# A change to a kernel

A Trainium2 kernel in raw Bass. Each change is traced through the code before it is run; then its result is given, and at the end why.

## The inputs

From the reference program:

~~~python
D_MODEL = 1024
BATCH = 1
SEQ = 128
DEPTH = 1
DEC_BATCH = 1
DEC_SEQ = 1024
PAST_LEN = 128
GRID_W = 64
RWKV_HEADS = 8
RWKV_HEAD_DIM = 64
RWKV_WIDTH = RWKV_HEADS * RWKV_HEAD_DIM
DECAY_LORA = 64
ICLR_LORA = 64
GATE_LORA = 128
N_DIRS = 2
FOURIER_GROUPS = 4
FOURIER_GROUP_DIM = 128
FOURIER_WIDTH = FOURIER_GROUPS * FOURIER_GROUP_DIM
N_BRANCHES = 2
D_FF = 2816
N_MOD = 9
NORM_EPS = 1e-6
GN_EPS = 64e-5
OFF_WD = 3 * RWKV_WIDTH
OFF_AD = OFF_WD + N_DIRS * DECAY_LORA
OFF_GD = OFF_AD + N_DIRS * ICLR_LORA
OFF_F = OFF_GD + GATE_LORA
OFF_GATE = OFF_F + FOURIER_WIDTH
PROJ_W = OFF_GATE + N_BRANCHES * D_MODEL
kernel_name = "hybrid_rwkv7_fnet_macaron_diffusion_step"
_drawn_inputs = setup_inputs
def setup_inputs(seed: int = 0) -> dict:
    key = jax.random.key(seed)
    ks = iter(jax.random.split(key, 40))
    nrm = lambda shape, s: jax.random.normal(next(ks), shape, jnp.float32) * s
    L, D = DEPTH, D_MODEL
    st_shape = (DEC_BATCH, DEPTH, RWKV_HEADS, RWKV_HEAD_DIM, RWKV_HEAD_DIM)
    conv = nrm((L, 3, 3 * RWKV_WIDTH), 0.2)
    conv = conv.at[:, 1].add(1.0)
    return {
        "x_prompt": nrm((BATCH, SEQ, D), 1.0),
        "x_sample": nrm((DEC_BATCH, DEC_SEQ, D), 1.0),
        "state_rwkv_fwd": nrm(st_shape, 0.5),
        "state_rwkv_bwd": nrm(st_shape, 0.5),
        "c": nrm((DEC_BATCH, D), 1.0),
        "c_ctx": nrm((D,), 1.0),
        "ada_w": nrm((L, D, N_MOD * D), 0.5 * D ** -0.5),
        "ada_b": nrm((L, N_MOD * D), 0.01),
        "norm_w": 1.0 + nrm((L, 3, D), 0.02),
        "ffn1_w13": nrm((L, D, 2 * D_FF), D ** -0.5),
        "ffn1_w2": nrm((L, D_FF, D), D_FF ** -0.5),
        "ffn2_w13": nrm((L, D, 2 * D_FF), D ** -0.5),
        "ffn2_w2": nrm((L, D_FF, D), D_FF ** -0.5),
        "w_in": nrm((L, D, PROJ_W), D ** -0.5),
        "gate_b": nrm((L, N_BRANCHES, D), 0.1),
        "conv_rkv": conv,
        "w0": nrm((L, N_DIRS, RWKV_WIDTH), 2.0) - 2.0,
        "w_up": nrm((L, N_DIRS, DECAY_LORA, RWKV_WIDTH), 0.5 * DECAY_LORA ** -0.5),
        "a0": nrm((L, N_DIRS, RWKV_WIDTH), 0.5),
        "a_up": nrm((L, N_DIRS, ICLR_LORA, RWKV_WIDTH), 0.5 * ICLR_LORA ** -0.5),
        "g_up": nrm((L, GATE_LORA, RWKV_WIDTH), GATE_LORA ** -0.5),
        "k_k": 0.85 + nrm((L, RWKV_WIDTH), 0.1),
        "k_a": 1.0 + nrm((L, RWKV_WIDTH), 0.1),
        "r_k": nrm((L, RWKV_HEADS, RWKV_HEAD_DIM), 0.1),
        "lnx_w": 1.0 + nrm((L, RWKV_WIDTH), 0.02),
        "lnx_b": nrm((L, RWKV_WIDTH), 0.02),
        "w_o_rwkv": nrm((L, RWKV_WIDTH, D), RWKV_WIDTH ** -0.5),
        "w_fourier": nrm((L, FOURIER_WIDTH, D), FOURIER_WIDTH ** -0.5),
        "w_out": nrm((L, D, D), D ** -0.5),
        "final_norm": 1.0 + nrm((D,), 0.02),
    }
def setup_inputs(seed=0):
    import zlib
    import numpy as np
    out = dict(_drawn_inputs(seed))
    spreads = {}
    factors = {'state_rwkv_fwd': 8.0,
     'state_rwkv_bwd': 8.0,
     'gate_b': 7.455,
     'lnx_w': 8.0,
     'lnx_b': 8.0,
     'final_norm': 2.932}
    for name, (base, spread) in spreads.items():
        noise = np.random.default_rng([zlib.crc32(name.encode()), seed]).standard_normal(out[name].shape)
        drawn = base * np.exp(spread * noise) if base else spread * noise
        out[name] = __import__('jax').numpy.asarray(drawn.astype(out[name].dtype))
    for name, factor in factors.items():
        out[name] = (out[name] * factor).astype(out[name].dtype)
    return out
~~~

## The kernel

This version passes the check below. Parts that the changes do not touch are left out, as marked.

~~~python
from contextlib import ExitStack, contextmanager
import numpy as np
import concourse.bass as bass
from concourse import mybir
ALU = mybir.AluOpType
ACT = mybir.ActivationFunctionType
F32 = mybir.dt.float32
F32R = mybir.dt.float32r
P = 128
D = 1024
KT = D // P
T_CTX = 128
T_LAT = 1024
T = T_CTX + T_LAT
CH = 384
NC = T // CH
F_TILES = 2816 // P
HEADS, HD = 8, 64
W = HEADS * HD
CT = W // P
CK = 64
FG, FD = 4, 128
LORA = 64
NTT = T // P
# ... lines 25 to 28 left out
J_WD, J_AD, J_GD, J_F, J_GATE = 12, 13, 14, 15, 19
J_END = 35
# ... lines 31 to 42 left out
class Kit:
# ... lines 44 to 50 left out
        self.gate = self.resident("gate", [P, 3, KT, 2])
        self.ones = self.resident("ones", [P, P])
        self.eps = self.resident("eps", [P, 2])
# ... lines 54 to 56 left out
    def sem(self, name):
        s = self.nc.alloc_semaphore(name)
        self.stage_sems.append(s)
        return s
# ... lines 61 to 66 left out
    def col(self, name, i=0, n=1):
        a = PACK[name][0]
        return self.vec[:, a + i:a + i + n]
# ... lines 70 to 98 left out
class Roots:
    SQ = 3
    def __init__(self, kit, ctx, tag, prev, banks, n_inv):
        self.kit, self.nc, self.prev, self.banks, self.n_inv = kit, kit.nc, prev, banks, n_inv
        buf = lambda name, shape: ctx.enter_context(kit.nc.sbuf_tensor(f"{name}_{tag}", shape, F32))
# ... lines 104 to 114 left out
    def square(self, eng, owner, c, i):
# ... lines 116 to 136 left out
    def root(self, act, c):
        act.wait_ge(self.stat_done, KT * (c + 1))
        self.nc.scalar.activation(self.inv[:, c % self.n_inv], self.kit.banks[self.banks[c]][:, 0:CH], ACT.Sqrt,
                                  scale=1.0 / D, bias=self.kit.eps[:, 0:1]).then_inc(self.rms_ready, 1)
    def reciprocal(self, dve, c):
        inv = self.inv[:, c % self.n_inv]
        dve.wait_ge(self.rms_ready, c + 1)
        self.nc.vector.reciprocal(inv, inv).then_inc(self.inv_ready, 1)
        dve.wait_ge(self.inv_ready, c + 1)
class Following(Roots):
    opens = False
    def __init__(self, kit, ctx, n, h_hi, h_lo, prev, banks):
        super().__init__(kit, ctx, f"n{n}", prev, banks, 2)
        self.n, self.h_hi, self.h_lo = n, h_hi, h_lo
        buf = lambda name, shape: ctx.enter_context(kit.nc.sbuf_tensor(f"{name}_n{n}", shape, F32))
# ... lines 152 to 154 left out
        self.xn_ready, self.hi_ready = kit.sem(f"xn_ready_n{n}"), kit.sem(f"hi_ready_n{n}")
        self.full_ready = [kit.sem(f"full_ready_{o}_n{n}") for o in ("act", "pool")]
        self.h_ready = [kit.sem(f"h_ready_{o}_n{n}") for o in ("pool", "dve")]
    def wait_ready(self, pe, c):
        for odd in range(2):
            pe.wait_ge(self.h_ready[odd], KT // 2 * (c + 1))
    def affine(self, c, k, cond):
        return (self.kit.scale[:, self.n, k, cond:cond + 1], self.kit.mod[:, 3 * self.n, k, cond:cond + 1])
    def full_free(self, eng, m):
        if m >= DEEP:
            eng.wait_ge(self.h_ready[(m - DEEP) % 2], (m - DEEP) // 2 + 1)
    def scaled(self, dve, m):
# ... lines 167 to 170 left out
        self.nc.vector.tensor_tensor(self.xn[m % DEEP], self.at(self.kit.x, k, c), self.inv[:, c % 2], ALU.mult)\
            .then_inc(self.xn_ready, 1)
    def low(self, eng, m):
# ... lines 174 to 180 stand in the diff
        for d in range(4):
            add(1, d)
# ... lines 183 to 186 left out
        self.reciprocal(dve, 0)
# ... lines 188 to 194 left out
        self.low(dve, 1)
        self.scaled(dve, 4)
        self.scaled(dve, 5)
        self.low(dve, 3)
# ... lines 199 to 201 left out
        self.low(dve, 5)
        self.scaled(dve, 7)
# ... lines 204 to 218 stand in the diff
        act.wait_ge(self.xn_ready, m + 1)
        for cond, a, b in segments(c):
            scale, shift = self.affine(c, k, cond)
# ... lines 222 to 224 left out
        if m % 2 == 0:
            self.full_free(act, m)
            for cond, a, b in segments(c):
                scale, shift = self.affine(c, k, cond)
# ... lines 229 to 231 left out
    def scalar(self, act, first_high):
# ... lines 233 to 251 left out
        for m in range(KT, NC * KT):
            if m == KT + 3:
                act.wait_ge(self.xn_ready, KT)
                self.root(act, 2)
            self.high(act, m)
    def odd_full(self, pool, m):
        c, k = divmod(m, KT)
        pool.wait_ge(self.xn_ready, m + 1)
        self.full_free(pool, m)
        for cond, a, b in segments(c):
            ins = self.nc.gpsimd.tensor_scalar(self.full[m % DEEP][:, a:b], self.xn[m % DEEP][:, a:b],
                                               *self.affine(c, k, cond), ALU.mult, ALU.add)
        ins.then_inc(self.full_ready[1], 1)
    def pool(self, pool):
        for i in range(4):
            self.square(pool, 1, 0, i)
        for i in range(3):
            self.square(pool, 1, 1, i)
# ... lines 270 to 276 stand in the diff
            if m in (3, 5, 6, 7):
                self.square(pool, 1, 2, (3, 5, 6, 7).index(m))
    def tensor(self, pe):
        self.stats(pe, 2)
class Opening:
# ... lines 282 to 288 left out
    def __init__(self, kit, ctx, scratch, tag):
        nc = kit.nc
        self.nc = nc
        with ExitStack() as before:
            self.first = before.enter_context(nc.sbuf_tensor("ada_first", [P, 2, 4, 2, D], F32))
# ... lines 294 to 298 left out
        self.kit, self.n, self.h_hi, self.h_lo = kit, 0, h_hi, h_lo
        buf = lambda name, shape: scratch.enter_context(nc.sbuf_tensor(f"{name}_n0", shape, F32))
# ... lines 301 to 309 left out
        (self.stat_done, self.rms_ready, self.inv_ready, self.xn_ready, self.hi_ready, self.full_ready,
         self.h_ready) = (kit.sem(f"{s}_n0") for s in (
# ... lines 312 to 316 left out
        self.S = {q: kit.sem(q) for q in names}
# ... lines 318 to 335 left out
        kit = self.kit
# ... lines 337 to 412 left out
    def scalar(self, act, split_weights):
        nc, kit, S = self.nc, self.kit, self.S
# ... lines 415 to 421 left out
        def root(c):
# ... lines 423 to 444 left out
        nc, kit, S = self.nc, self.kit, self.S
# ... lines 446 to 479 left out
        S = self.S
# ... lines 481 to 502 left out
        nc, kit = self.nc, self.kit
# ... lines 504 to 509 left out
        kit = self.kit
# ... lines 511 to 524 left out
    def vector(self, dve, split_weights):
        nc, kit, S = self.nc, self.kit, self.S
        def low(m):
            c, k = divmod(m, KT)
            dve.wait_ge(self.hi_ready, m + 1)
            dve.wait_ge(self.full_ready, m + 1)
            nc.vector.tensor_tensor(self.at(self.h_lo, k, c), self.full[m % DEEP],
                                    self.at(self.h_hi, k, c).bitcast(F32), ALU.subtract).then_inc(self.h_ready, 1)
# ... lines 533 to 556 left out
def hidden_stage(kit, tag, tiles, ku, w_up, w_down, norm, moving, combine, gate, prev=None, after=None):
# ... lines 558 to 571 left out
    part = Part()
    part.tiles, part.pairs, part.up_done, part.x_added, part.g_ready, part.w_ready = \
        tiles, pairs, up_done, x_added, g_ready, w_ready
    with ExitStack() as ctx:
        buf = lambda name, shape, dt=F32: ctx.enter_context(nc.sbuf_tensor(f"{name}_{tag}", shape, dt))
# ... lines 577 to 652 left out
        def scalar(act):
            def high(q, f, slot, pair, first):
# ... lines 655 to 661 left out
            def step(i, par, c, early, last):
# ... lines 663 to 697 left out
        def low(dve, q, f, slot):
            dve.wait_ge(w_hi_ready[q], f + 1)
            nc.vector.tensor_tensor(wlo[q][:, slot], raw_of(q, slot), whi[q][:, slot].bitcast(F32),
                                    ALU.subtract).then_inc(w_ready[q], 1)
# ... lines 702 to 706 left out
        def vector(dve):
# ... lines 708 to 715 left out
            def step(i, par, c, early, last):
# ... lines 717 to 878 left out
def ffn(kit, tag, n, w13, w2, prev=None):
# ... lines 880 to 890 left out
        self.ident, self.pair_ones = self.squares[:, 0], self.squares[:, 1]
# ... lines 892 to 896 left out
def projection(kit, mix, x_saved, cst, kd_sum, streams, v_back, g_last, prev):
# ... lines 898 to 908 left out
    S = {q: kit.sem("wo_" + q) for q in names}
# ... lines 910 to 912 left out
    ORDER = [J_WD, J_AD] + list(range(8, 12)) + list(range(4, 8)) + list(range(0, 4)) + list(range(J_GD, J_END))
    CONV_AT, V_AT, WT, W_AT = 2, 2, 6, 10
    FOLD = 8
    part = lambda c: slice(c * CH, (c + 1) * CH)
# ... lines 917 to 919 left out
    window = lambda p: divmod(p - W_AT, WT) if W_AT <= p < W_AT + WT * CT else (None, None)
# ... lines 921 to 923 left out
    with ExitStack() as ctx:
        buf = lambda name, shape, dt=F32: ctx.enter_context(nc.sbuf_tensor(name, shape, dt))
# ... lines 926 to 934 left out
        row = buf("row_out", [P, 2, T + 4])
# ... lines 936 to 942 left out
        def sync(sp):
            sp.wait_ge(prev.up_done, prev.tiles * 3)
            for p in range(2):
                sp.dma_start(raw[:, p], kit.dram["w_in"][ORDER[p]]).then_inc(loaded[p], 16)
# ... lines 947 to 951 left out
            def load_keys(kc):
# ... lines 953 to 955 left out
                sp.dma_start(kk[:, kc % 2], mix[CT + kc]).then_inc(kk_in[kc % 2], 16)
            def store_operands(ct, d):
                for q, out in enumerate(outs(d)):
                    sp.wait_ge(S["out_ready"], outs_before(ct, d) + q + 1)
                    sp.dma_start(by_chunk(streams[d, q, ct]), out).then_inc(stored[d], 16)
# ... lines 961 to 963 left out
            for p in range(J_END):
                j, par = ORDER[p], p % 2
# ... lines 966 to 971 stand in the diff
                    sp.dma_start(mix[j][:, T_CTX:T], row[:, par, T_CTX + 3:T + 3]).then_inc(row_stored[par], 16)
                else:
# ... lines 974 to 978 left out
                    if J_F <= j < J_GATE:
                        sp.wait_ge(S["fold_step"], FOLD * (j - J_F + 1))
                    sp.dma_start(mix[j], row[:, par, 0:T]).then_inc(row_stored[par], 16)
# ... lines 982 to 997 left out
                if w == 0:
# ... lines 999 to 1004 left out
                    sp.dma_start(k_row, mix[CT + ct]).then_inc(S["k_in"], 16)
                    if ct + 1 < CT:
                        load_keys(ct + 1)
                if w == 3:
# ... lines 1009 to 1011 left out
                    else:
# ... lines 1013 to 1023 stand in the diff
        def scalar(act):
            def high(p, first=False):
# ... lines 1026 to 1029 left out
            def first_weights():
                high(0, True)
                high(1, True)
# ... lines 1033 to 1051 left out
            def kept(ct, d):
                act.wait_ge(S["a_ready"], 6 * ct + (3 if d else 6))
                nc.scalar.activation(keep[:, d], learn[:, d], ACT.Identity, scale=kit.col("k_a", ct),
                                     bias=cst.one_minus_ka[:, ct:ct + 1]).then_inc(S["tka_ready"], 1)
# ... lines 1056 to 1064 left out
            def square(kc):
# ... lines 1066 to 1069 left out
            def root(kc, c):
# ... lines 1071 to 1132 left out
        def low(dve, p):
            dve.wait_ge(w_hi_ready, p + 1)
            nc.vector.tensor_tensor(wlo[:, p % 2], raw[:, p % 2], whi[:, p % 2].bitcast(F32), ALU.subtract)\
                .then_inc(w_ready, 1)
# ... lines 1137 to 1140 left out
        def vector(dve):
# ... lines 1142 to 1168 left out
            def divide(kc, chunks=range(NC)):
                for c in chunks:
                    m, v = kc * NC + c + 1, sq[:, part(c)]
                    dve.wait_ge(S["kk_rooted"], m)
                    nc.vector.tensor_scalar(v, v, 1e-12, None, ALU.max).then_inc(S["kk_guarded"], 1)
                    dve.wait_ge(S["kk_guarded"], m)
                    nc.vector.reciprocal(v, v).then_inc(S["kk_inverted"], 1)
                    dve.wait_ge(S["kk_inverted"], m)
                    nc.vector.tensor_tensor(kk[:, kc % 2, part(c)], kk[:, kc % 2, part(c)], v, ALU.mult)\
                        .then_inc(S["kk_ready"], 1)
# ... lines 1179 to 1207 left out
            def fold(p):
                tt, n = nc.vector.tensor_tensor, FOLD * (ORDER[p] - J_F)
                halves = row[:, p % 2, T_CTX:T].rearrange("p (h r c) -> p h r c", h=2, c=GRID // 2)
                left, right = halves[:, 0], halves[:, 1]
                apart, together = edges[:, 0], edges[:, 1]
                dve.wait_ge(evicted, p * 3 + 3)
                if n:
                    dve.wait_ge(S["fold_step"], n)
                tt(apart, halves[:, :, 1:8, 0], halves[:, :, 15:8:-1, 0], ALU.subtract).then_inc(S["fold_step"], 1)
                tt(together, halves[:, :, 1:8, 0], halves[:, :, 15:8:-1, 0], ALU.add).then_inc(S["fold_step"], 1)
                tt(left[:, 0, 1:32], left[:, 0, 1:32], right[:, 0, 31:0:-1], ALU.subtract).then_inc(S["fold_step"], 1)
                tt(left[:, 1:16, 1:32], left[:, 1:16, 1:32], right[:, 15:0:-1, 31:0:-1], ALU.subtract)\
                    .then_inc(S["fold_step"], 1)
                dve.wait_ge(S["fold_step"], n + 3)
                for half, src in ((left, apart), (right, together)):
                    nc.vector.tensor_copy(half.rearrange("p (k r) c -> p k r c", k=2)[:, :, 1:8, 0], src)\
                        .then_inc(S["fold_step"], 1)
                nc.vector.scalar_tensor_tensor(right[:, 0, 1:32], right[:, 0, 1:32], 2.0, left[:, 0, 31:0:-1], ALU.mult,
                                               ALU.add).then_inc(S["fold_step"], 1)
                dve.wait_ge(S["fold_step"], n + 4)
                nc.vector.scalar_tensor_tensor(right[:, 1:16, 1:32], right[:, 1:16, 1:32], 2.0, left[:, 15:0:-1, 31:0:-1],
                                               ALU.mult, ALU.add).then_inc(S["fold_step"], 1)
# ... lines 1230 to 1239 stand in the diff
                    convolve(p)
                if p == W_AT - 1:
                    divide(0)
                ct, w = window(p)
                if w == 0 and ct + 1 < CT:
                    scale(ct + 1)
                if w == 1:
                    add_up(ct, 1)
# ... lines 1248 to 1256 stand in the diff
                    products(ct, 0)
        def gpsimd(pool):
            norm.pool(pool)
            pool.wait_ge(saved, 16 * KT)
            for ct in range(CT):
# ... lines 1262 to 1264 left out
                r = row[:, (V_AT + ct) % 2]
# ... lines 1266 to 1286 left out
        def tensor(pe):
# ... lines 1288 to 1300 left out
            def sums(kc, c):
# ... lines 1302 to 1327 left out
            for p in range(2, J_END):
                for c in range(NC):
# ... lines 1330 to 1338 left out
                    if p == W_AT - 1:
# ... lines 1340 to 1343 left out
                        if c == 2:
                            sums(0, 2)
# ... lines 1346 to 1354 left out
def scans(kit, cst, streams, v_rows, n_blocks, x_blocks, o, g_last, states_in, states_out, prev):
    nc = kit.nc
    NU = 2 * NTT
    AR, BKV, NKR = 6, 5, 5
    BL = 16
    names = ("masks_in", "preset", "states_in", "states_out", "am_done", "am_ready", "n_out", "n45_ready",
             "n_out_act", "lane_step", "turned_block", "full6", "free6", "full7", "free7", "u_done", "u_act", "u_dve", "z_done",
             "z_ready", "zg_ready", "o_done", "o_ready", "a_done", "a_out", "wa_done", "wa_out", "wy_done")
    S = {q: kit.sem("sc_" + q) for q in names}
    ar_loaded = [kit.sem(f"sc_ar_loaded{p}") for p in range(AR)]
    bkv_loaded = [kit.sem(f"sc_bkv_loaded{p}") for p in range(BKV)]
    x_out = [kit.sem(f"sc_x_out{p}") for p in range(2)]
    n_in = [kit.sem(f"sc_n_in{p}") for p in range(2)]
    x_in = [kit.sem(f"sc_x_in{p}") for p in range(2)]
# ... lines 1369 to 1372 left out
    with ExitStack() as ctx:
        buf = lambda name, shape, dt=F32: ctx.enter_context(nc.sbuf_tensor("sc_" + name, shape, dt))
        nkr = buf("nkr", [P, NKR, 2, CT, 2, 2, CK])
        n45 = buf("n45", [P, 2, 2, HEADS, CK])
        xy16 = buf("xy16", [P, 2, 2, HEADS, CK])
# ... lines 1378 to 1388 left out
        live = lambda k: 0 <= k < NU
# ... lines 1390 to 1392 left out
        slots = range(-4, NU + 1)
# ... lines 1394 to 1400 left out
        diagonal = lambda v: v.rearrange("p (g r) -> p g r", g=2)[:, :, 0:8 * BL].rearrange(
            "p g (s t) -> p g s t", t=BL)[:, :, :, 0:8]
        matrix = lambda v: v[:, 0:BL * BL].rearrange("p (s t) -> p s t", t=BL)
# ... lines 1404 to 1406 left out
        def blocks_of(k, c, b):
# ... lines 1408 to 1413 stand in the diff
        def load_bkv(sp, k):
# ... lines 1415 to 1421 left out
        def load_unit(sp, k):
            if live(k):
                if k >= AR:
                    sp.wait_ge(S["z_done"], 2 * (k - AR) + 2)
                load_ar(sp, k)
                if k >= BKV:
                    sp.wait_ge(S["full7"], f7(k - BKV, "kb1"))
                load_bkv(sp, k)
# ... lines 1430 to 1441 stand in the diff
                    sp.wait_ge(S["turned_block"], k + 1)
                    sp.dma_start(x_blocks[k].rearrange("w p f -> p w f"), lane_x[:, k % 2, :, 0:BL * BL]).then_inc(x_out[k % 2], 16)
                if m >= 0:
                    load_unit(sp, m + 5)
                k = m + 2
                if live(k):
# ... lines 1448 to 1460 stand in the diff
                    sp.dma_start(states_out[d], z[:, 0, d]).then_inc(S["states_out"], 16)
            sp.wait_ge(S["states_out"], 32)
            prev.rows_out(sp)
        def gpsimd(pool):
# ... lines 1465 to 1470 left out
            nc.gpsimd.memset(xy16[:], 0.0).then_inc(S["preset"], 1)
            nc.gpsimd.memset(n45[:], 0.0).then_inc(S["preset"], 1)
# ... lines 1473 to 1481 stand in the diff
                                        g_last[:, m % 2, :, 2 * (m // 2) + c:2 * (m // 2) + c + 1]
                                        .broadcast_to([P, CT, HD]), ALU.mult).then_inc(S["zg_ready"], 1)
            def blocks_out(k):
                pool.wait_ge(S["am_ready"], 4 * k + 4)
                for c in range(1 if k < 2 else 2):
                    for b in range(4):
                        pool.dma_start(*blocks_of(k, c, b)).then_inc(S["n_out"], 16)
            def lanes_in(k):
                pool.wait_ge(S["n_out"], 64 * (k + 1) if k < 2 else 128 * k)
                if k < 2:
                    pool.wait_ge(S["n_out_act"], 64 * (k + 1))
                if k >= 2:
# ... lines 1494 to 1506 stand in the diff
        def scalar(act):
            copy = lambda out, src: nc.scalar.activation(out, src, ACT.Copy)
            def turn_block(k):
                act.wait_ge(S["lane_step"], LANE * (k + 1))
                copy(matrix(lane_x[:, k % 2, 1]).rearrange("p t s -> p s t"), matrix(lane_x[:, k % 2, 0]))\
                    .then_inc(S["turned_block"], 1)
            def from6(n, q, out):
                act.wait_ge(S["full6"], f6(n, q))
                copy(out, bank[6][:]).then_inc(S["free6"], 1)
            def from7(n, q, out):
                act.wait_ge(S["full7"], f7(n, q))
                copy(out, bank[7][:]).then_inc(S["free7"], 1)
            def corrected(m, c):
                act.wait_ge(S["u_done"], 2 * m + c + 1)
                copy(uv[half(c), m % 2, :, 0, c], bank[0][half(c), 0:CT * HD].rearrange("p (c i) -> p c i", c=CT))\
                    .then_inc(S["u_act"], 1)
            def level(k, w):
                act.wait_ge(S["am_ready"], 4 * k + 4)
                if k >= 2:
                    act.wait_ge(S["full6"], f6(k - 2, ("q4", "q5")[w]))
# ... lines 1527 to 1536 left out
            def values(n):
                act.wait_ge(S["full7"], f7(n, "v"))
# ... lines 1539 to 1541 left out
                ins.then_inc(S["free7"], 1)
            def turned_keys(n, c):
                act.wait_ge(S["full7"], f7(n, f"kb{c}"))
                copy(kb[:, n % 2, :, c], bank[7][:].rearrange("p (c i) -> p c i", c=CT)).then_inc(S["free7"], 1)
            for m in slots:
                n = m + 1
                if m + 4 < 2:
                    act.wait_ge(S["am_ready"], 4 * (m + 4) + 4)
                    for b in range(4):
                        act.dma_start(*blocks_of(m + 4, 1, b)).then_inc(S["n_out_act"], 16)
                if live(m - 1) and first_visit(m - 1):
                    outputs(m - 1)
                if m + 2 == 0:
                    act.wait_ge(S["preset"], 7)
                if live(m + 2):
                    turn_block(m + 2)
                if live(m):
                    corrected(m, 0)
                if live(n):
# ... lines 1561 to 1566 stand in the diff
                if live(m):
                    corrected(m, 1)
# ... lines 1569 to 1583 left out
        def vector(dve):
            tt = nc.vector.tensor_tensor
            dve.wait_ge(S["masks_in"], 16)
# ... lines 1587 to 1589 left out
            def plus_one(n, q):
                dve.wait_ge(S["full6"], f6(n, q))
                tt(q_plus[:], eights(bank[6][:]), masks[:, M_EYE].rearrange("p (h t) -> p h t", h=1)
                   .broadcast_to([P, HEADS, CK]), ALU.add).then_inc(S["free6"], 1)
            def corrected(m, c):
                dve.wait_ge(S["u_done"], 2 * m + c + 1)
                nc.vector.tensor_copy(uv[half(c), m % 2, :, 1, c], bank[1][half(c), 0:CT * HD].rearrange("p (c i) -> p c i", c=CT))\
                    .then_inc(S["u_dve"], 1)
            def masked(k, r, e):
                dve.wait_ge(S["am_done"], 2 * k + r + 1)
                tt(nkr[:, k % NKR, e, 2 * r:2 * r + 2].rearrange("p x c m t -> p (x c) (m t)"),
                   bank[4 + e][:].rearrange("p (x f) -> p x f", x=4),
                   masks[:, M_WITHIN].rearrange("p (x f) -> p x f", x=1).broadcast_to([P, 4, 2 * CK]),
                   ALU.mult).then_inc(S["am_ready"], 1)
# ... lines 1604 to 1612 left out
            def row(k, s):
                L, base = 7 - s, LANE * k
                N, X = diagonal(lane_n[:, k % 2]), diagonal(lane_x[:, k % 2, 0])
                if s == 6:
                    if k == 0:
                        dve.wait_ge(S["preset"], 7)
                    dve.wait_ge(n_in[k % 2], 16 * (k // 2 + 1))
                    if k >= 2:
                        dve.wait_ge(x_out[k % 2], 16 * (k // 2))
                    nc.vector.tensor_copy(X[:, :, 6, 7:8], N[:, :, 6, 7:8]).then_inc(S["lane_step"], 1)
                    return
                done = base + 2 * (6 - s) - 1
                p = prod[:, 0:2 * L * L].rearrange("p (g t j) -> p g t j", g=2, t=L)
                dve.wait_ge(S["lane_step"], done)
                tt(p, N[:, :, s:s + 1, s + 1:8].broadcast_to([64, 2, L, L]),
                   X[:, :, s + 1:8, s + 1:8].rearrange("p g j t -> p g t j"), ALU.mult).then_inc(S["lane_step"], 1)
                dve.wait_ge(S["lane_step"], done + 1)
                nc.vector.tensor_reduce(X[:, :, s, s + 1:8], p, mybir.AxisListType.X, ALU.add)\
                    .then_inc(S["lane_step"], 1)
            def corner(k, step):
                done = LANE * k + 13 + step
                N, X = matrix(lane_n[:, k % 2]), matrix(lane_x[:, k % 2, 0])
                p = prod[:].rearrange("p (i t j) -> p i t j", i=8, t=8)
                dve.wait_ge(S["lane_step"], done)
                if step == 0:
                    ins = tt(p, N[:, 0:8, 8:16].rearrange("p i (t j) -> p i t j", t=1).broadcast_to([64, 8, 8, 8]),
                             X[:, 8:16, 8:16].rearrange("p (i j) t -> p i t j", i=1).broadcast_to([64, 8, 8, 8]),
                             ALU.mult)
                elif step == 2:
                    ins = tt(p, X[:, 0:8, 0:8].rearrange("p i (t j) -> p i t j", t=1).broadcast_to([64, 8, 8, 8]),
                             half_way[:].rearrange("p (i j) t -> p i t j", i=1).broadcast_to([64, 8, 8, 8]), ALU.mult)
                else:
# ... lines 1645 to 1651 stand in the diff
                if live(k):
                    masked(k, 0, 0)
                if live(m):
                    corrected(m, 0)
                if live(k):
                    masked(k, 0, 1)
# ... lines 1658 to 1661 left out
                if live(k):
                    masked(k, 1, 0)
                if live(l):
                    row(l, 6)
# ... lines 1666 to 1686 left out
        def tensor(pe):
# ... lines 1688 to 1790 left out
            for m in slots:
# ... lines 1792 to 1835 left out
                if live(n):
# ... lines 1837 to 1841 left out
                    ins.then_inc(S["full6"], 1)
                    turn_keys(n, 1)
                    pe.wait_ge(S["a_out"], n + 1)
                    pe.wait_ge(S["free6"], f6(n, "x64"))
# ... lines 1846 to 1853 left out
                if live(n):
                    if n:
                        pe.wait_ge(S["u_act"], 2 * n)
                        pe.wait_ge(S["u_dve"], 2 * n)
# ... lines 1858 to 1862 left out
    part = Part()
    part.engines(sync, scalar, vector, gpsimd, tensor)
    return part
def head_norm(kit, cst, mix, o, kd_sum, o_hi, o_lo, waves):
    nc = kit.nc
    s = {q: kit.sem("hn_" + q) for q in (
        "loaded", "mean_done", "centered", "rk_ones", "rk_ready", "squared", "var_done", "rooted", "inverted", "scaled",
# ... lines 1870 to 1881 stand in the diff
        bank = lambda m, q: kit.banks[4 * (m % 2) + q][:, 0:CH]
        waves_bank = lambda u: kit.banks[4 * (u % 2) + 3]
        def skewed(stages):
            for t in range(steps + max(lag for lag, _ in stages)):
                for lag, piece in stages:
                    if 0 <= t - lag < steps:
# ... lines 1888 to 1899 stand in the diff
            sp.dma_start(waves.dft[:], kit.dram["dft_latents"]).then_inc(s["dft_in"], 16)
        def tensor(pe):
            def sums(m):
                if m >= 2:
                    pe.wait_ge(s["rooted"], m - 1)
                nc.tensor.matmul(bank(m, 0), cst.pair_ones, at(o, m), start=True, stop=True).then_inc(s["mean_done"], 1)
            def variance(m):
# ... lines 1907 to 1913 stand in the diff
                nc.tensor.matmul(bank(m, 1), rk_ones[:, ct_of(m)], at(kd_sum, m), start=True, stop=True)\
                    .then_inc(s["bonus_done"], 1)
            def gate(m):
                if m >= 2:
                    pe.wait_ge(s["gated"], m - 1)
                elif m == 0:
                    pe.wait_ge(s["loaded"], 32)
                nc.tensor.matmul(bank(m, 2), g_up[:, ct_of(m) * P:(ct_of(m) + 1) * P], gd[:, part(m)],
                                 start=True, stop=True).then_inc(s["gate_done"], 1)
            def channels(u):
# ... lines 1924 to 1933 left out
                for q in range(FG):
# ... lines 1935 to 1937 left out
                    if u > 2:
                        i, odd = (u - 3) % 4, (u - 3) // 4
                        ins = nc.tensor.matmul(out[:, q * FD:(q + 1) * FD],
# ... lines 1941 to 1947 stand in the diff
                act.wait_ge(s["rk_ready"], m + 1)
                nc.scalar.activation(at(r, m), at(o, m), ACT.Square).then_inc(s["squared"], 1)
            def root(m):
                act.wait_ge(s["var_done"], m + 1)
                nc.scalar.activation(at(r, m), bank(m, 0), ACT.Sqrt, scale=1.0 / HD, bias=kit.eps[:, 1:2])\
                    .then_inc(s["rooted"], 1)
            def affine(m):
                act.wait_ge(s["scaled"], m + 1)
                nc.scalar.activation(at(r, m), at(o, m), ACT.Identity, scale=kit.col("lnx_w", ct_of(m)),
                                     bias=kit.col("lnx_b", ct_of(m))).then_inc(s["affine"], 1)
            def high(m):
                act.wait_ge(s["gated"], m + 1)
                nc.scalar.activation(at(o_hi, m), at(o, m), ACT.Copy).then_inc(s["hi_ready"], 1)
            def channels(u):
# ... lines 1962 to 1969 left out
                elif u == 2:
                    ins = nc.scalar.activation(waves.g_left[0:2, :], src[0:2, :], ACT.Copy)
# ... lines 1972 to 1978 stand in the diff
                nc.vector.scalar_tensor_tensor(at(o, m), bank(m, 0), -1.0 / HD, at(o, m), ALU.mult, ALU.add)\
                    .then_inc(s["centered"], 1)
            def normed(m):
                dve.wait_ge(s["rooted"], m + 1)
                nc.vector.reciprocal(at(kd_sum, m), at(r, m)).then_inc(s["inverted"], 1)
                dve.wait_ge(s["inverted"], m + 1)
                nc.vector.tensor_tensor(at(o, m), at(o, m), at(kd_sum, m), ALU.mult).then_inc(s["scaled"], 1)
            def bonus(m):
                dve.wait_ge(s["bonus_done"], m + 1)
                dve.wait_ge(v_loaded[ct_of(m)], 16)
                nc.vector.tensor_tensor(at(v, m), bank(m, 1), at(v, m), ALU.mult).then_inc(s["bonus_v"], 1)
            def gated(m):
                dve.wait_ge(s["with_bonus"], m + 1)
                dve.wait_ge(s["gate_done"], m + 1)
# ... lines 1993 to 2004 stand in the diff
                nc.gpsimd.tensor_tensor(at(v, m), at(v, m), at(r, m), ALU.add).then_inc(s["with_bonus"], 1)
            def low(m):
                pool.wait_ge(s["hi_ready"], m + 1)
                nc.gpsimd.tensor_tensor(at(o_lo, m), at(o, m), at(o_hi, m).bitcast(F32), ALU.subtract)\
                    .then_inc(s["lo_ready"], 1)
            skewed([(0, weighted), (2, with_bonus), (3, low)])
# ... lines 2011 to 2017 left out
        buf = lambda name, shape: before.enter_context(nc.sbuf_tensor(name, shape, F32))
# ... lines 2019 to 2026 left out
def fourier(kit, waves, f_hi, f_lo, x_saved, prev):
# ... lines 2028 to 2031 left out
    with ExitStack() as ctx:
        buf = lambda name, shape, dt=F32: ctx.enter_context(nc.sbuf_tensor(name, shape, dt))
# ... lines 2034 to 2040 left out
        ORDER = [4, 5, 6, 7, 0, 1, 2, 3]
# ... lines 2042 to 2147 left out
    part = Part()
    part.engines(sync, scalar, vector, gpsimd, tensor)
    part.s, part.before = s, prev.s
# ... lines 2151 to 2154 left out
        self.kit, self.nc, self.mix = kit, kit.nc, mix
# ... lines 2156 to 2193 left out
        at = norm.at
# ... lines 2195 to 2235 left out
def program(nc, dram, y_out, states_out):
    scratch = lambda name, shape, dt=F32: nc.dram_tensor(name, shape, dt).ap()
    mix, x_saved = scratch("mix", (J_END, P, T)), scratch("x_saved", (KT, P, T))
    streams, v_back = scratch("streams", (2, 4, CT, P, T)), scratch("v_back", (CT, P, T))
    n_blocks = scratch("n_blocks", (2 * NTT, HEADS, 2, 4, 16, 16))
    x_blocks = scratch("x_blocks", (2 * NTT, 2, 64, 256))
    with ExitStack() as ctx:
        kit = Kit(nc, ctx, dram)
        mixer = ExitStack()
        with ExitStack() as decays:
            with kit.stage():
                first = ffn(kit, "ffn1", 0, "ffn1_w13", "ffn1_w2")
                cst = Constants(kit, mixer)
# ... lines 2249 to 2305 left out
def kernel(x_prompt, x_sample, state_rwkv_fwd, state_rwkv_bwd, c, c_ctx, ada_w, ada_b, norm_w, ffn1_w13, ffn1_w2,
# ... lines 2307 to 2315 left out
    pair_ones = np.kron(np.eye(2, dtype=np.float32), np.ones((HD, HD), np.float32))
# ... lines 2317 to 2347 left out
~~~

## The check

Each version is built for the chip and then run in the instruction-level simulator with its race detector on. The run must end, and the outputs must be finite and agree with the reference within bounds. A version can fail by a data race, a semaphore race, a deadlock, NaN or inf, wrong values, a read of memory that it has not written, or a refusal by the build. The simulator fills memory that was never written with NaN and refuses most reads of bytes that still belong to an earlier tile.

## Change 1, to the kernel above

~~~diff
--- before.py
+++ after.py
@@ -174,7 +174,7 @@
         c, k = divmod(m, KT)
         eng.wait_ge(self.hi_ready, m + 1)
         eng.wait_ge(self.full_ready[m % 2], m // 2 + 1)
-        engine = self.nc.vector if m % 2 else self.nc.gpsimd
+        engine = self.nc.vector if m % 2 or m >= KT else self.nc.gpsimd
         engine.tensor_tensor(self.at(self.h_lo, k, c), self.full[m % DEEP], self.at(self.h_hi, k, c).bitcast(F32),
                              ALU.subtract).then_inc(self.h_ready[m % 2], 1)
     def beside_vector(self, dve, add):
@@ -204,15 +204,19 @@
         add(2, 6)
         add(2, 7)
     def vector(self, dve):
+        self.reciprocal(dve, 1)
         self.low(dve, 7)
+        dve.wait_ge(self.h_ready[0], KT // 2)
         for m in range(KT, NC * KT):
-            if m % KT == 0:
-                if m > KT:
-                    dve.wait_ge(self.xn_ready, KT)
-                self.reciprocal(dve, m // KT)
+            if m == 2 * KT:
+                self.low(dve, m - 2)
+                self.low(dve, m - 1)
+                dve.wait_ge(self.xn_ready, KT)
+                self.reciprocal(dve, 2)
             self.scaled(dve, m)
-            if (m - 2) % 2 and m - 2 > KT - 1:
+            if KT <= m - 2 < 2 * KT - 2 or m - 2 >= 2 * KT:
                 self.low(dve, m - 2)
+        self.low(dve, NC * KT - 2)
         self.low(dve, NC * KT - 1)
     def high(self, act, m):
         c, k = divmod(m, KT)
@@ -270,7 +274,7 @@
         for m in range(NC * KT):
             if m % 2:
                 self.odd_full(pool, m)
-            else:
+            elif m < KT:
                 self.low(pool, m)
             if m == 1:
                 self.square(pool, 1, 1, 3)
@@ -966,6 +970,11 @@
                 if p + 2 < J_END:
                     sp.wait_ge(w_ready, p + 1)
                     sp.dma_start(raw[:, par], kit.dram["w_in"][ORDER[p + 2]]).then_inc(loaded[par], 16)
+                ct, w = window(p)
+                if w == 4:
+                    store_operands(ct, 1)
+                if w == (4 if ct == CT - 1 else 5):
+                    store_operands(ct, 0)
                 if conv_index(p) is not None:
                     sp.wait_ge(conv_done, conv_index(p) + 1)
                     sp.dma_start(mix[j][:, 0:T_CTX], row[:, par, 1:T_CTX + 1]).then_inc(row_stored[par], 16)
@@ -1013,11 +1022,6 @@
                         rows_stored(11)
                         sp.wait_ge(v_stored[1], 32)
                     sp.dma_start(r_row, mix[ct]).then_inc(S["r_in"], 16)
-                ct, w = window(p)
-                if w == 4:
-                    store_operands(ct, 1)
-                if w == (4 if ct == CT - 1 else 5):
-                    store_operands(ct, 0)
         def rows_out(sp):
             for par in range(2):
                 sp.wait_ge(row_stored[par], rows_before(par, J_END))
@@ -1230,10 +1234,10 @@
             for d in range(2):
                 nc.vector.memset(g_pad[:, d, :, 0:1], 1.0).then_inc(S["pads"], 1)
             for p in range(J_END):
+                if p and J_F <= ORDER[p - 1] < J_GATE:
+                    fold(p - 1)
                 if 2 <= p + 1 < J_END:
                     low(dve, p + 1)
-                if p and J_F <= ORDER[p - 1] < J_GATE:
-                    fold(p - 1)
                 if p == W_AT - 2:
                     scale(0)
                 if conv_index(p) is not None:
@@ -1248,9 +1252,9 @@
                 if w == 2:
                     add_up(ct, 0)
                 if w == 3 and ct + 1 < CT:
-                    divide(ct + 1, (0, 1))
+                    divide(ct + 1, (0,))
                 if w == 4 and ct + 1 < CT:
-                    divide(ct + 1, (2,))
+                    divide(ct + 1, (1, 2))
                 if w == 4:
                     products(ct, 1)
                 if w == (4 if ct == CT - 1 else 5):
@@ -1408,6 +1412,10 @@
             at = 64 * c + BL * b
             return (n_blocks[k, :, c, b].rearrange("h s t -> s h t"),
                     nkr[at:at + BL, k % NKR, :, :, c, 0, BL * b:BL * b + BL].rearrange("s e x t -> s (e x) t"))
+        def inverses_of(k, c, b):
+            at = 64 * c + BL * b
+            return (xy16[at:at + BL, k % 2, :, :, BL * b:BL * b + BL].rearrange("s w h t -> s (w h) t"),
+                    x_blocks[k].rearrange("w (h c b) (s t) -> c b s (w h) t", c=2, b=4, t=BL)[c, b])
         def load_ar(sp, k):
             for q in range(2):
                 sp.dma_start(*ar_of(k, q)).then_inc(ar_loaded[k % AR], 16)
@@ -1430,12 +1438,15 @@
         def first_loads(sp):
             load_unit(sp, 0)
             sp.dma_start(masks[:], kit.dram["masks"]).then_inc(S["masks_in"], 16)
+            load_unit(sp, 1)
+            load_unit(sp, 2)
             for d in range(2):
                 sp.dma_start(z[:, 1, d], states_in[d]).then_inc(S["states_in"], 16)
         prev.follow_loads = first_loads
         def sync(sp):
-            for k in range(1, 5):
-                load_unit(sp, k)
+            sp.wait_ge(n_in[0], 16)
+            load_unit(sp, 3)
+            load_unit(sp, 4)
             for m in slots:
                 k = m + 2
                 if live(k):
@@ -1448,13 +1459,9 @@
                     sp.wait_ge(x_out[k % 2], 16 * (k // 2 + 1))
                     if k >= 2:
                         sp.wait_ge(S["full7"], f7(k - 2, "y32"))
-                    for c in range(2):
+                    for c in range(2 if k else 1):
                         for b in range(4):
-                            at = 64 * c + BL * b
-                            sp.dma_start(xy16[at:at + BL, k % 2, :, :, BL * b:BL * b + BL]
-                                         .rearrange("s w h t -> s (w h) t"),
-                                         x_blocks[k].rearrange("w (h c b) (s t) -> c b s (w h) t", c=2, b=4, t=BL)[c, b]
-                                         ).then_inc(x_in[k % 2], 16)
+                            sp.dma_start(*inverses_of(k, c, b)).then_inc(x_in[k % 2], 16)
                 if m in (1, 2):
                     d = m - 1
                     sp.wait_ge(S["z_ready"], 2 * d + 2)
@@ -1473,9 +1480,9 @@
             pool.wait_ge(S["preset"], 5)
             for p in range(2):
                 nc.gpsimd.memset(lane_x[:, p, 0, 0:BL * (BL + 1):BL + 1], 1.0).then_inc(S["preset"], 1)
-            pool.wait_ge(S["masks_in"], 16)
-            pool.wait_ge(S["states_in"], 32)
             def grown(m, c):
+                if m == 0 and c == 0:
+                    pool.wait_ge(S["states_in"], 32)
                 if m or c:
                     pool.wait_ge(S["z_ready"], 2 * m + (1 if c else -1))
                 nc.gpsimd.tensor_tensor(zg[:, c], z_of(m),
@@ -1494,13 +1501,12 @@
                     pool.wait_ge(S["lane_step"], LANE * (k - 1))
                 pool.dma_start(lane_n[:, k % 2, 0:BL * BL], n_blocks[k].rearrange("h c b s t -> (h c b) (s t)"))\
                     .then_inc(n_in[k % 2], 16)
-            grown(0, 0)
             for m in slots:
                 if live(m):
                     grown(m, 1)
                 if live(m + 4):
                     blocks_out(m + 4)
-                if 0 < m + 1 < NU:
+                if live(m + 1):
                     grown(m + 1, 0)
                 if live(m + 4):
                     lanes_in(m + 4)
@@ -1561,6 +1567,10 @@
                     from7(n, "y", y[:].rearrange("p h t -> p (h t)"))
                 if live(m + 2):
                     level(m + 2, 0)
+                if m + 2 == 0:
+                    act.wait_ge(x_out[0], 16)
+                    for b in range(4):
+                        act.dma_start(*inverses_of(0, 1, b)).then_inc(x_in[0], 16)
                 if live(n):
                     from6(n, "x32", x_wide[:].rearrange("p h t -> p (h t)"))
                     from7(n, "y32", y_wide[:].rearrange("p h t -> p (h t)"))
@@ -1645,7 +1655,17 @@
                     ins = nc.vector.tensor_reduce(half_way[:] if step == 1 else X[:, 0:8, 8:16], p,
                                                   mybir.AxisListType.X, ALU.add)
                 ins.then_inc(S["lane_step"], 1)
-            for m in slots:
+            def lanes(l):
+                for s in range(6, -1, -1):
+                    row(l, s)
+                for step in range(4):
+                    corner(l, step)
+            for k in range(3):
+                for r, e in ((0, 0), (0, 1), (1, 0), (1, 1)):
+                    masked(k, r, e)
+            lanes(0)
+            lanes(1)
+            for m in slots[3:]:
                 n, l, k = m + 1, m + 3, m + 4
                 if live(m - 1) and not first_visit(m - 1):
                     outputs(m - 1)
@@ -1870,12 +1890,14 @@
         "affine", "bonus_done", "bonus_v", "with_bonus", "gate_done", "gated", "hi_ready", "lo_ready",
         "f_in", "dft_in", "g_done", "g_ready")}
     r_loaded, v_loaded = ([kit.sem(f"hn_{q}_loaded{ct}") for ct in range(CT)] for q in "rv")
+    r_first = [kit.sem(f"hn_r_first{c}") for c in range(NC)]
     with ExitStack() as ctx:
         buf = lambda name, shape, dt=F32: ctx.enter_context(nc.sbuf_tensor(name, shape, dt))
         r, v = buf("hn_r", [P, CT, T]), buf("hn_v", [P, CT, T])
         gd, g_up = buf("hn_gd", [P, T]), buf("hn_g_up", [P, W])
         rk_ones = buf("hn_rk_ones", [P, CT, P])
         f, cs = buf("fo_f", [P, FG, T]), buf("fo_cs", [P, 2 * FD])
+        one_root = buf("hn_one_root", [P, 1])
         steps = CT * NC
         ct_of, part = (lambda m: m // NC), (lambda m: slice(m % NC * CH, m % NC * CH + CH))
         at = lambda a, m: a[:, ct_of(m), part(m)]
@@ -1888,12 +1910,16 @@
                         piece(t - lag)
         def sync(sp):
             for ct in range(CT):
-                sp.dma_start(r[:, ct], mix[ct]).then_inc(r_loaded[ct], 16)
+                if ct == 0:
+                    for c in range(NC):
+                        sp.dma_start(r[:, 0, part(c)], mix[0][:, part(c)]).then_inc(r_first[c], 16)
+                else:
+                    sp.dma_start(r[:, ct], mix[ct]).then_inc(r_loaded[ct], 16)
+                sp.dma_start(v[:, ct], mix[2 * CT + ct]).then_inc(v_loaded[ct], 16)
                 if ct == 0:
                     sp.dma_start(g_up[:], kit.dram["g_up"]).then_inc(s["loaded"], 16)
                     sp.dma_start(gd[:], mix[J_GD]).then_inc(s["loaded"], 16)
-                sp.dma_start(v[:, ct], mix[2 * CT + ct]).then_inc(v_loaded[ct], 16)
-                if ct == 0:
+                if ct == 1:
                     sp.dma_start(cs[:], kit.dram["dft_features"]).then_inc(s["f_in"], 16)
                     sp.dma_start(f[:], mix[J_F:J_GATE].rearrange("c p t -> p c t")).then_inc(s["f_in"], 16)
             sp.dma_start(waves.dft_ctx[:], kit.dram["dft_context"]).then_inc(s["dft_in"], 16)
@@ -1907,7 +1933,7 @@
                 pe.wait_ge(s["squared"], m + 1)
                 nc.tensor.matmul(bank(m, 0), cst.pair_ones, at(r, m), start=True, stop=True).then_inc(s["var_done"], 1)
             def bonus(m):
-                pe.wait_ge(s["rk_ones"], CT)
+                pe.wait_ge(s["rk_ones"], ct_of(m) + 1)
                 pe.wait_ge(s["rk_ready"], m + 1)
                 if m >= 2:
                     pe.wait_ge(s["bonus_v"], m - 1)
@@ -1941,7 +1967,7 @@
                                                f[:, q, T_CTX + 512 * (1 - odd):][:, i * P:(i + 1) * P],
                                                cs[:, odd * FD:(odd + 1) * FD], start=True, stop=True)
                 ins.then_inc(s["g_done"], 1)
-            skewed([(0, sums), (1, bonus), (1, variance), (2, gate), (2, channels)])
+            skewed([(0, sums), (1, bonus), (1, variance), (2, gate), (3, channels)])
         def scalar(act):
             def square(m):
                 act.wait_ge(s["centered"], m + 1)
@@ -1972,7 +1998,8 @@
                 else:
                     ins = nc.scalar.activation(waves.g[:, u - 3], src[:], ACT.Copy)
                 ins.then_inc(s["g_ready"], 1)
-            skewed([(0, square), (1, root), (2, channels), (2, affine), (3, high)])
+            nc.scalar.activation(one_root[:], kit.eps[:, 0:1], ACT.Sqrt)
+            skewed([(0, square), (1, root), (2, affine), (3, channels), (3, high)])
         def vector(dve):
             def center(m):
                 dve.wait_ge(s["mean_done"], m + 1)
@@ -1993,12 +2020,12 @@
                 nc.vector.tensor_tensor(at(o, m), bank(m, 2), at(v, m), ALU.mult).then_inc(s["gated"], 1)
             skewed([(0, center), (2, bonus), (3, gated), (1, normed)])
         def gpsimd(pool):
-            for ct in range(CT):
-                nc.gpsimd.tensor_scalar(rk_ones[:, ct], cst.pair_ones, kit.col("r_k", ct), None, ALU.mult)\
-                    .then_inc(s["rk_ones"], 1)
             def weighted(m):
-                pool.wait_ge(r_loaded[ct_of(m)], 16)
+                pool.wait_ge(r_loaded[ct_of(m)] if ct_of(m) else r_first[m], 16)
                 nc.gpsimd.tensor_tensor(at(kd_sum, m), at(r, m), at(kd_sum, m), ALU.mult).then_inc(s["rk_ready"], 1)
+                if m % NC == 0:
+                    nc.gpsimd.tensor_scalar(rk_ones[:, ct_of(m)], cst.pair_ones, kit.col("r_k", ct_of(m)), None, ALU.mult)\
+                        .then_inc(s["rk_ones"], 1)
             def with_bonus(m):
                 pool.wait_ge(s["affine"], m + 1)
                 pool.wait_ge(s["bonus_v"], m + 1)
~~~

### Trace

1. The diff in its order.
   - `Following.low`: lows with `m >= KT` run on VectorE.
   - `Following.vector`: `reciprocal(1)` moves first, with a wait `h_ready[0] >= 4` and a new low schedule.
   - `Following.pool`: even lows only for `m < KT`.
   - Projection `sync`: `store_operands` moves ahead of the row store.
   - Projection `vector`: `fold(p - 1)` moves before `low(dve, p + 1)`, and the `divide` chunks split 1+2 instead of 2+1.
   - Scans loads: `inverses_of` helper; units 1 and 2 in `first_loads`; units 3 and 4 behind `n_in[0] >= 16`.
   - Scans `sync`: four of unit 0's eight `xy16` loads move to ScalarE's queue.
   - Scans `gpsimd`: two startup waits removed or moved; `grown(0, 0)` moves into the loop.
   - Scans `vector`: units 0 to 2 are masked first, then `lanes(0)` and `lanes(1)`, then `slots[3:]`.
   - Head norm: `r_first` semaphores, load order, `rk_ones` inside `weighted`, `channels` lag 3, and `one_root`.

2. Is every low issued once? Before the loop, VectorE has lows 1, 3, 5, 7 and the pool has 0, 2, 4, 6. In the loop, m = 10..15 give 8..13. m = 16 gives 14 and 15, m = 17 gives none, m = 18..23 give 16..21, and the tail gives 22 and 23. All 24 are covered.

3. Can `h_ready[0]`, now raised by two engines, be met by the wrong increment? The pool's four increments are waited for by `dve.wait_ge(self.h_ready[0], KT // 2)` before low 8. From there VectorE alone raises it. `full_free` for slot m needs count (m-DEEP)//2+1, still in index order. Closed.

4. Does `reciprocal(2)` deadlock? At m = 16 VectorE first waits for `hi_ready` 15 and 16. ScalarE reaches high 14 and 15 after `root(act, 2)` at m = 11, which needs `xn_ready >= 8` and the statistics. All of `scaled` 8..15 are already issued, so odd full 15 and even full 14 have their inputs. `root(2)` overwrites `inv` slot 0 only after `xn_ready` 8, as before. `reciprocal(1)` ahead of low 7 needs `rms_ready` 2; its producer sits in a left-out part of `scalar`, but high 7 has no printed dependence on it either way.

5. `store_operands` at p waits for `out_ready` from VectorE's `products` at the same p. For ct = 0, w = 4, p = 14: its `r_row` load was issued earlier, at p = 12. The weight load for p + 2 still precedes it. Row p's store is merely delayed, and it gates the eviction of p + 2, later than `products` at p. At p = 15 both `store_operands(0, 0)` and the row store occur; the row store waits for `fold_step` 8, produced at VectorE's p = 16, whose predecessor `products(0, 0)` is at p = 15. No cycle.

6. Does `fold(p-1)` before `low(p+1)` block? It waits for `evicted` of row p-1, whose weights were finished by `low(p-1)` earlier. Sync's iteration p needs `w_ready` p+1 from `low(p)`, also earlier. The eviction needs nothing of low p+1. The `divide` split keeps the count order m = kc*3+c+1; the chunk order stays 0, 1, 2, so `kk_ready` values are reached in the same sequence, chunk 1 one window later. `kk[ct+1]`'s consumers are in left-out lines.

7. Scans VectorE. Originally m = -4 masks unit 0; m = -3 masks 1 and solves lane 0; m = -2 masks 2 and solves lane 1. The new prologue does the same work, and m = -1 resumes with n = 0, l = 2, k = 3. The five `nkr` slots hold 0, 1, 2. `am_ready` reaches 12. The lane count is 1 + 6*2 + 4 = 17: corner steps wait for LANE*k + 13 + step, which fits LANE = 17. `row(1, 5)` waits for 17 + 1, covering the last reader of `prod` in `corner(0, 3)`. `row(0, 6)` waits for `preset` 7, also covering lane 1.

8. Pool: k = 0 sends 4 blocks and n_out = 64; k = 1 makes 128; k = 2 adds 128 for 256, which equals 128*k. `lanes_in(2)` also waits for `lane_step` 17, from `lanes(0)`, which needs `n_in[0]` 16. `blocks_out(3)` needs `masked(3)` at m = -1, after `lanes(1)`, whose `n_in[1]` was issued at m = -3. `grown(0, 0)` comes at m = -1 through `live(m + 1)`, then `grown(0, 1)` at m = 0. No cycle. The dropped `masks_in` wait: the printed pool operands are `lane_x`, `xy16`, `n45`, `zg`, `z`, `g_last` and, in its DMAs, `nkr`, `n_blocks` and `lane_n`; VectorE keeps its own `masks_in` wait. `states_in` 32 still precedes the first read of z.

9. Sync's `n_in[0] >= 16`: could unit 2's increments meet it? Unit 2's load is behind `lane_step` 17, behind VectorE's own wait for 16. Units 3 and 4 are needed no earlier than `masked(3)`, while unit 0's lane load needs only unit 0. Closed.

10. Unit 0's inverse loads: sync takes c = 0 and ScalarE c = 1, 4*16 each, total 128 on `x_in[0]` as before. ScalarE waits `x_out[0] >= 16`, so DRAM `x_blocks[0]` has landed; the Trainium skill's DMA page says only the full completion count gives that order. The presets were waited for at 7. Partitions 64+16b are disjoint from sync's 16b. Sync writes `x_blocks[0]` after `turned_block` 1, which ScalarE raised earlier in the same trip, so no cycle. Unit 2's increments follow `full7` of unit 0's `y32`, which consumed the buffer.

11. `first_loads` now fills `ar` and `bkv` slots 1 and 2 in the preceding stage's tail. Unit 0 already needs stored streams there; which bytes slots 1 and 2 share with the projection, and where `follow_loads` is called, is left out. This stays open.

12. Head norm: chunks 0, 1, 2 of r have their own semaphores and `weighted(m)` picks `r_first[m]` for m = 0..2, `r_loaded` above. `rk_ones[ct]` is written at m = 0, 3, 6, 9; `bonus(m)` waits for ct+1. VectorE's reciprocal overwrites `kd_sum(m)` after `rooted` m+1; PE issues `bonus` before `variance`, and matmuls complete in order per the Trainium skill's TensorE page, so the read is over. `channels` at lag 3 on both engines: PE's u at t = u+3 needs ScalarE's u-2 from t = u+1; ScalarE's `affine(u+1)` needs `scaled` from t = u+2. `f_in` is still raised twice. `one_root` is a private [P, 1] written from initialised `eps` and never read; growth is 4 bytes per partition before rounding.

13. Every printed count and order closes. The riskiest new access is ScalarE's load of `xy16` from `x_blocks[0]`, closed by `act.wait_ge(x_out[0], 16)`; the residual doubt is the early fill of slots 1 and 2 and unseen consumers. A pass is expected.

Verdict before the run: it passes the check (chance of passing: 81 in 100).

### Result

The version failed with a semaphore race.

~~~text
SemaphoreRace: Pool (I-5647) waits for semaphore $214 sc_n_out_act >= 64, which can be met by Activation (I-1777) (incremented it to 16), Activation (I-1778) (incremented it to 32), Activation (I-1779) (incremented it to 48), Activation (I-1780) (incremented it to 64) and also by Activation (I-1778) (incremented it to 32), Activation (I-1779) (incremented it to 48), Activation (I-1780) (incremented it to 64), Activation (I-1782) (incremented it to 80): on hardware the wait may pass after either.
~~~

## Trying a fix

Pool's `lanes_in(0)` waits for `n_out_act` >= 64, meant to count unit 0's four ScalarE block stores (I-1777 to I-1780). I-1782, likely unit 1's first, can supply the last 16 while I-1777 is still in flight: 48 + 16. ScalarE holds unit 1's stores only behind `am_ready` >= 8. Formerly slot -3 ran `row(0, 6)`, which waits for `n_in[0]`, after `masked(1, 1, 0)`; the fourth mask likely followed it, so the eighth count came after Pool's wait. The new `for k in range(3)` prologue raises `am_ready` to 12 before `lanes(0)`, and that order is gone. Unit 1's ScalarE stores must come after Pool's first wait. Pool issues the `n_in[0]` load after it, so that count supplies the order and the mask prologue stays. `n_out` is safe: Pool issues its stores after its own waits.

~~~diff
--- before.py
+++ after.py
@@ -1553,4 +1553,6 @@
                 n = m + 1
                 if m + 4 < 2:
+                    if m + 4 == 1:
+                        act.wait_ge(n_in[0], 16)
                     act.wait_ge(S["am_ready"], 4 * (m + 4) + 4)
                     for b in range(4):
~~~

Pool's wait for 64 now precedes the `n_in[0]` load, and that load precedes unit 1's ScalarE stores. The load needs only unit 0's masks and stores, so no cycle appears. Unit 2's increment of `n_in[0]` follows `lane_step` 17, behind VectorE's wait for the first 16, so the new wait has no rival. No space or semaphore is added. The remaining risk is a second fault in the early loads or in left-out lines, which the first message may have hidden. Chance of passing: 82 in 100.

The patched version passed the check.

The pass bears out the missing order: the patch cures the fault, though it was not run on a chip. The mask prologue stays. Given up is the overlap of unit 1's ScalarE stores with unit 0's lane load, for whose landing ScalarE's whole queue now waits. "The load needs only unit 0's masks and stores" leaves out Pool's `pool.wait_ge(S["preset"], 5)`. "Unit 1's ScalarE stores must come after Pool's first wait" is too strict: an order after all four of unit 0's ScalarE stores had arrived would also do. The fourth mask's old place is a guess at left-out lines.

## Why change 1 failed

A wait for at least a count is safe from a further increment that could stand in for a counted one only if that increment comes after the wait or after every increment that the wait counted. DMAs in flight together come in no such order; the Trainium skill's DMA page warns that two of them on one semaphore can fill a count before the earlier data has landed. Before the change `row(0, 6)` likely stood between. A chip could be harmed: `lane_n` could load stale `n_blocks[0]` (not run).

The trace in hindsight. Step 7 stopped short at "The new prologue does the same work". That holds for the set of operations, but the step did not compare the waits between them. It recorded "`am_ready` reaches 12" without asking who waits for 8.

Step 8 then summed only `n_out`. It never took up `pool.wait_ge(S["n_out_act"], 64 * (k + 1))`, the next wait in the same function. `n_out` is safe there because Pool itself issues `blocks_out(1)` after `lanes_in(0)`; `n_out_act` is raised from another queue and had no such order.

The printed lines showed the missing order before the run: `am_ready` 4 and 8 are the only printed waits ahead of ScalarE's two groups, and the prologue has every `masked` of units 0 to 2 ahead of `lanes(0)`. Step 9 put the right question, whether a later unit could meet the wait, but only to `n_in[0]`. Its answer holds, and the patched version rests on that same count. Step 13's "Every printed count and order closes" was false.

To carry over. When a change moves work ahead of a wait on the same engine, list every DMA and every other semaphore increment on other queues that this work releases. For each semaphore they share with an earlier group, check that the later increments are ordered after the wait for the earlier group's count, or after all the increments which that wait counted.
